# Attention tail and output-projection input: probability tiles moved to another pool, the early pool closed sooner, the `hb2` pool split in two, and the first half of the head outputs loaded and split inside the attention loop

A Trainium2 kernel in Tile, reviewed for correctness before it was run.

## The reference

~~~python
import jax, jax.numpy as jnp
from jax import lax
import numpy as np
D_MODEL = 1024
BATCH = 1
SEQ = 1024
DEPTH = 1
CONV_CH = D_MODEL
CONV_WIDTH = 31
N_HEADS = 16
HEAD_DIM = 64
ATTN_DIM = N_HEADS * HEAD_DIM
DILATION_GROUPS = ((128, 1), (512, 4), (2048, 16))
ATTN_BLOCK = 128
D_FF = 2816
FFN_CONV_WIDTH = 3
EPS = 1e-6
SPLITS = (2 * CONV_CH, 2 * CONV_CH + ATTN_DIM, 2 * CONV_CH + 2 * ATTN_DIM, 2 * CONV_CH + 3 * ATTN_DIM)
IN_COLS = 2 * CONV_CH + 3 * ATTN_DIM + 2 * D_MODEL
kernel_name = "hybrid_conformer_conv_dilated_attn_block"
def rms_norm(x, g):
    xf = x.astype(jnp.float32)
    xf = xf * lax.rsqrt(jnp.mean(xf * xf, axis=-1, keepdims=True) + EPS)
    return (xf * g.astype(jnp.float32)).astype(x.dtype)
def causal_depthwise_conv(u, w, b):
    width, ch = w.shape
    out = lax.conv_general_dilated(
        u, w[:, None, :].astype(u.dtype), window_strides=(1,), padding=[(width - 1, 0)],
        dimension_numbers=('NWC', 'WIO', 'NWC'), feature_group_count=ch)
    return out + b.astype(u.dtype)
def alibi_slopes(n_heads):
    return 2.0 ** (-8.0 * jnp.arange(1, n_heads + 1, dtype=jnp.float32) / n_heads)
def dilated_window_attention(q, k, v, slopes, window, dilation):
    B, S, H, Dh = q.shape
    n_back = window // dilation
    L = S // dilation
    nb = -(-L // ATTN_BLOCK)
    Lp = nb * ATTN_BLOCK
    def to_sub(t):
        t = t.reshape(B, L, dilation, H, Dh).transpose(0, 2, 1, 3, 4).reshape(B * dilation, L, H, Dh)
        t = jnp.pad(t, ((0, 0), (0, Lp - L), (0, 0), (0, 0)))
        return t.reshape(B * dilation, nb, ATTN_BLOCK, H, Dh)
    def with_prev(t):
        prev = jnp.pad(t, ((0, 0), (1, 0), (0, 0), (0, 0), (0, 0)))[:, :-1]
        return jnp.concatenate([prev, t], axis=2)
    qb = to_sub(q)
    kc = with_prev(to_sub(k))
    vc = with_prev(to_sub(v))
    scores = jnp.einsum('nbqhd,nbkhd->nbhqk', qb, kc)
    steps = (jnp.arange(ATTN_BLOCK)[:, None] + ATTN_BLOCK) - jnp.arange(2 * ATTN_BLOCK)[None, :]
    valid = (steps >= 0) & (steps <= n_back)
    first_block = (jnp.arange(nb) == 0)[:, None, None]
    prev_cols = (jnp.arange(2 * ATTN_BLOCK) < ATTN_BLOCK)[None, None, :]
    valid = valid[None] & ~(first_block & prev_cols)
    dist = (steps * dilation).astype(jnp.float32)
    scores = scores - slopes[:, None, None] * dist
    scores = jnp.where(valid[None, :, None], scores, -jnp.inf)
    m = jnp.max(scores, axis=-1, keepdims=True)
    p = jnp.exp(scores - m)
    den = jnp.sum(p, axis=-1)
    o = jnp.einsum('nbhqk,nbkhd->nbqhd', p, vc) / jnp.swapaxes(den, 2, 3)[..., None]
    lse = jnp.swapaxes(m[..., 0] + jnp.log(den), 2, 3)
    def from_sub(t):
        rest = t.shape[3:]
        t = t.reshape(B, dilation, Lp, *rest)[:, :, :L]
        return jnp.swapaxes(t, 1, 2).reshape(B, S, *rest)
    return from_sub(o), from_sub(lse)
def setup_inputs(seed: int = 0) -> dict:
    key = jax.random.key(seed)
    ks = jax.random.split(key, 18)
    f32 = jnp.float32
    def nrm(k, shape, scale):
        return jax.random.normal(k, shape, f32) * scale
    return {
        'x': nrm(ks[0], (BATCH, SEQ, D_MODEL), 1.0),
        'norm1_g': 1.0 + nrm(ks[1], (DEPTH, D_MODEL), 0.1),
        'w_in': nrm(ks[2], (DEPTH, D_MODEL, IN_COLS), D_MODEL ** -0.5),
        'gate_b': nrm(ks[3], (DEPTH, 2 * D_MODEL), 0.02),
        'conv_w': nrm(ks[4], (DEPTH, CONV_WIDTH, CONV_CH), CONV_WIDTH ** -0.5),
        'conv_b': nrm(ks[5], (DEPTH, CONV_CH), 0.02),
        'conv_norm_g': 1.0 + nrm(ks[6], (DEPTH, CONV_CH), 0.1),
        'w_conv_out': nrm(ks[7], (DEPTH, CONV_CH, D_MODEL), CONV_CH ** -0.5),
        'q_norm_g': 1.0 + nrm(ks[8], (DEPTH, HEAD_DIM), 0.1),
        'k_norm_g': 1.0 + nrm(ks[9], (DEPTH, HEAD_DIM), 0.1),
        'w_attn_out': nrm(ks[10], (DEPTH, ATTN_DIM, D_MODEL), ATTN_DIM ** -0.5),
        'w_out': nrm(ks[11], (DEPTH, D_MODEL, D_MODEL), D_MODEL ** -0.5),
        'norm2_g': 1.0 + nrm(ks[12], (DEPTH, D_MODEL), 0.1),
        'w_up': nrm(ks[13], (DEPTH, D_MODEL, 2 * D_FF), D_MODEL ** -0.5),
        'ffn_conv_w': nrm(ks[14], (DEPTH, FFN_CONV_WIDTH, 2 * D_FF), FFN_CONV_WIDTH ** -0.5),
        'ffn_conv_b': nrm(ks[15], (DEPTH, 2 * D_FF), 0.02),
        'w_down': nrm(ks[16], (DEPTH, D_FF, D_MODEL), D_FF ** -0.5),
    }
def reference(x, norm1_g, w_in, gate_b, conv_w, conv_b, conv_norm_g, w_conv_out,
              q_norm_g, k_norm_g, w_attn_out, w_out, norm2_g, w_up, ffn_conv_w,
              ffn_conv_b, w_down):
    B, S, _ = x.shape
    slopes = alibi_slopes(N_HEADS)
    for l in range(DEPTH):
        h = rms_norm(x, norm1_g[l])
        z = h @ w_in[l].astype(h.dtype)
        glu_in, q, k, v, gate_logits = jnp.split(z, SPLITS, axis=-1)
        a_val, a_gate = jnp.split(glu_in, 2, axis=-1)
        a = a_val * jax.nn.sigmoid(a_gate)
        a = causal_depthwise_conv(a, conv_w[l], conv_b[l])
        a = jax.nn.silu(rms_norm(a, conv_norm_g[l]))
        y_a = a @ w_conv_out[l].astype(a.dtype)
        q = rms_norm(q.reshape(B, S, N_HEADS, HEAD_DIM), q_norm_g[l]).astype(jnp.float32) * HEAD_DIM ** -0.5
        k = rms_norm(k.reshape(B, S, N_HEADS, HEAD_DIM), k_norm_g[l]).astype(jnp.float32)
        v = v.reshape(B, S, N_HEADS, HEAD_DIM).astype(jnp.float32)
        outs, lses = [], []
        for window, dilation in DILATION_GROUPS:
            o_g, lse_g = dilated_window_attention(q, k, v, slopes, window, dilation)
            outs.append(o_g)
            lses.append(lse_g)
        mix = jax.nn.softmax(jnp.stack(lses), axis=0)
        o = jnp.einsum('gbsh,gbshd->bshd', mix, jnp.stack(outs))
        o = o.astype(x.dtype).reshape(B, S, ATTN_DIM)
        y_b = o @ w_attn_out[l].astype(o.dtype)
        g = jax.nn.sigmoid(gate_logits + gate_b[l].astype(gate_logits.dtype))
        g_a, g_b = jnp.split(g, 2, axis=-1)
        x = x + (g_a * y_a + g_b * y_b) @ w_out[l].astype(x.dtype)
        h = rms_norm(x, norm2_g[l])
        u = causal_depthwise_conv(h @ w_up[l].astype(h.dtype), ffn_conv_w[l], ffn_conv_b[l])
        u_val, u_gate = jnp.split(u, 2, axis=-1)
        x = x + (jax.nn.silu(u_gate) * u_val) @ w_down[l].astype(x.dtype)
    return x
_drawn_inputs = setup_inputs
def setup_inputs(seed=0):
    import zlib
    import numpy as np
    out = dict(_drawn_inputs(seed))
    spreads = {}
    factors = {'gate_b': 8.0, 'conv_b': 4.126, 'q_norm_g': 4.121, 'k_norm_g': 3.58, 'ffn_conv_b': 4.043}
    for name, (base, spread) in spreads.items():
        noise = np.random.default_rng([zlib.crc32(name.encode()), seed]).standard_normal(out[name].shape)
        drawn = base * np.exp(spread * noise) if base else spread * noise
        out[name] = __import__('jax').numpy.asarray(drawn.astype(out[name].dtype))
    for name, factor in factors.items():
        out[name] = (out[name] * factor).astype(out[name].dtype)
    return out
~~~

## The kernel before

This version passed the check below.

Parts that the change does not touch are left out, as marked.

~~~python
from collections import deque
from contextlib import ExitStack
import numpy as np
import concourse.bass as bass
import concourse.bacc as bacc
import concourse.tile as tile
from concourse import mybir
from concourse.bass_utils import run_bass_kernel_spmd
from concourse.masks import make_identity
from concourse._compat import with_exitstack
F32 = mybir.dt.float32
F32R = mybir.dt.float32r
AF = mybir.ActivationFunctionType
ALU = mybir.AluOpType
AX = mybir.AxisListType
PSUM = bass.MemoryType.PSUM
DRAM = bass.MemoryType.DRAM
P = 128
D = 1024
T = 1024
KT = D // P
H = 16
DH = 64
DFF = 2816
FT = DFF // P
CW = 31
FW = 3
EPS = 1e-6
LAG = 2
WARM = 7
FRONT = (1, 1, 0, 0, 0, 1, 0, 1)
BEHIND = (1, 1, 1, 1, 0, 1, 1, 0)
BACK = 5
PLAIN = (10, 11)
LATE = (12, 13, 14, 15)
PAIRS = ((0, 1), (2, 3), (4, 5), (6, 7), (8, 9))
COVER = 15
C_CW = 0
C_CB = C_CW + KT * CW
C_CG = C_CB + KT
C_GB = C_CG + KT
C_FW = C_GB + 2 * KT
C_FB = C_FW + 2 * FT * FW
C_QG = C_FB + 2 * FT
C_KG = C_QG + 1
C_N = C_KG + 1
@with_exitstack
def block_kernel(ctx: ExitStack, tc: tile.TileContext, x, xT, x0, g2, pack, mask,
# ... lines 49 to 51 left out
    cst = ctx.enter_context(tc.tile_pool(name="cst", bufs=1))
    wp = ctx.enter_context(tc.tile_pool(name="wp", bufs=1))
    psA = ctx.enter_context(tc.tile_pool(name="psA", bufs=2, space=PSUM))
    psB = ctx.enter_context(tc.tile_pool(name="psB", bufs=4, space=PSUM))
    dr = ctx.enter_context(tc.tile_pool(name="dr", bufs=1, space=DRAM))
    def big_ps(name):
        return psA.tile([P, T], F32, tag="A", name=name)
    def bank_ps(name):
        return psB.tile([P, 512], F32, tag="B", name=name)
    pk = cst.tile([P, C_N], F32, name="pk")
    ident = cst.tile([P, P], F32, name="ident")
    ones = cst.tile([P, P], F32, name="ones")
    mhalf = cst.tile([P, 8], F32, name="mhalf")
    qkg = cst.tile([P, 1], F32, name="qkg")
    def split(hi, lo, src):
        act.activation(hi, src, AF.Copy)
        dve.tensor_tensor(out=lo, in0=src, in1=hi.bitcast(F32), op=ALU.subtract)
    def stage(src, name):
        raw = wp.tile([P, 1024], F32, tag="raw", bufs=4, name=f"raw_{name}")
        sp.dma_start(raw.rearrange("p (a b) -> p a b", a=src.shape[1]) if len(src.shape) == 3 else raw, src)
        return raw
    def wsplit(src, name):
        hi = wp.tile([P, 1024], F32R, tag="whi", bufs=4, name=f"hi_{name}")[:, : src.shape[1]]
        lo = wp.tile([P, 1024], F32R, tag="wlo", bufs=4, name=f"lo_{name}")[:, : src.shape[1]]
# ... lines 76 to 115 left out
    def spill(dst, src):
        sp.dma_start(dst.bitcast(F32), src.bitcast(F32))
    def fetch(dst, src):
        sp.dma_start(dst.bitcast(F32), src.bitcast(F32))
    dq = [[dr.tile([P, 4, T], F32R, name=f"dq{i}_{a}") for a in range(2)] for i in range(2)]
    dk = [[dr.tile([P, 4, T], F32R, name=f"dk{i}_{a}") for a in range(2)] for i in range(2)]
    dv = [dr.tile([P, 8, 8, P], F32R, name=f"dv{i}") for i in range(2)]
    dh = dr.tile([P, KT, T], F32, name="dh")
    db12 = [dr.tile([P, 4, 512], F32R, name=f"db12_{i}") for i in range(2)]
    dgate = [dr.tile([P, T], F32, name=f"dgate{i}") for i in range(16)]
    da = dr.tile([P, KT, T], F32, name="da")
    dya = [dr.tile([P, T], F32, name=f"dya{i}") for i in range(8)]
    do_ = [dr.tile([P, KT, T], F32, name=f"do{i}") for i in range(2)]
    dff = [dr.tile([P, T], F32, name=f"dff{i}") for i in range(FT)]
    dx2 = [dr.tile([P, D], F32, name=f"dx2_{i}") for i in range(8)]
    dform = [[dr.tile([P, 1024], F32R, name=f"dform{f}_{i}") for i in range(7)] for f in range(3)]
    HALVES = (slice(0, 512), slice(512, 1024))
# ... lines 133 to 153 left out
    def side_steps(hT, da, firsts, seconds):
        aT = []
        uses = []
        def ask_weights(src, name):
            raw = stage(src, name)
            hi = wp.tile([P, 1024], F32R, tag="whi", bufs=4, name=f"hi_{name}")
            lo = wp.tile([P, 1024], F32R, tag="wlo", bufs=4, name=f"lo_{name}")
# ... lines 161 to 168 left out
        def gate(c, half):
            def go(w):
# ... lines 171 to 181 left out
                sg = cst.tile([P, 512], F32, tag="f2", bufs=2, name=f"gs_{c}_{half}")
# ... lines 183 to 186 left out
        def conv_out(c, half):
            def go(w):
# ... lines 189 to 195 left out
                ya = cst.tile([P, 512], F32, tag="f2", bufs=2, name=f"ya_{c}_{half}")
# ... lines 197 to 233 left out
    edge = ctx.enter_context(tc.tile_pool(name="edge", bufs=1, side="right"))
    edge.tile([P, 248], F32, name="edge")
    hb1_cm = tc.tile_pool(name="hb1", bufs=1, side="right", reuse_waits="tile")
    hb1 = hb1_cm.__enter__()
    def hb_tiles(pl, name):
        t = [[pl.tile([P, KT, 512], F32R, tag=f"hb{a}{h}", name=f"{name}{a}{h}") for a in range(2)]
             for h in range(2)]
        return [[t[h][a] for h in range(2)] for a in range(2)]
    p1a_cm = tc.tile_pool(name="ph1a", bufs=1, side="right")
    p1a = p1a_cm.__enter__()
    p1_cm = tc.tile_pool(name="ph1", bufs=1)
    p1 = p1_cm.__enter__()
    if True:
        t4 = lambda name, dt=F32: p1a.tile([P, 1024], dt, tag="t4", bufs=4, name=name)
        g1c = p1.tile([P, KT], F32, name="g1c")
        bias2 = p1.tile([P, KT], F32, name="bias2")
        xt_ = [[p1.tile([P, CW - 1 + T], F32, tag="apad", bufs=10, name=f"xT{half}_{i}") for i in range(4)]
# ... lines 251 to 256 left out
        raw0 = [wp.tile([P, 1024], F32, tag="raw", bufs=4, name=f"raw_gv{n}") for n in range(4)]
# ... lines 258 to 268 left out
        def natural(tt):
            xn[tt] = t4(f"xn_{tt}") if tt > 1 else p1.tile([P, CW - 1 + T], F32, tag="apad", bufs=10, name=f"xn_{tt}")[:, 0:T]
# ... lines 271 to 282 left out
        st1 = p1.tile([P, 2, 8], F32, name="st1")
        fr = p1.tile([P, 8], F32R, name="fr")
        ones_r = p1.tile([P, P], F32R, name="ones_r")
# ... lines 286 to 296 left out
        def diagonals(half):
            c = slice(4 * half, 4 * half + 4)
            dgs[half] = [p1.tile([P, 527], F32R, tag="csum", bufs=1, name=f"dg_{half}")[:, 0:512],
                         p1.tile([P, T], F32R, tag="sqacc", bufs=1, name=f"dgl_{half}")[:, 0:512]]
# ... lines 301 to 325 left out
        wfirst = [[wp.tile([P, 1024], F32R, tag=t, bufs=4, name=f"{t}_gv{n}") for n in range(4)] for t in ("whi", "wlo")]
# ... lines 327 to 341 left out
        def padded(c):
            a = p1.tile([P, CW - 1 + T], F32, tag="apad", bufs=10, name=f"apad_{c}")
# ... lines 344 to 365 left out
        ENG = mybir.EngineType
        HH, HL, LH = ((0, 0),), ((0, 1),), ((1, 0),)
        a, b = range(4), range(4, 8)
        with tc.manual_schedule(engines={ENG.Activation, ENG.DVE, ENG.PE}):
# ... lines 370 to 415 left out
            rows[0] = p1.tile([P, T], F32, tag="sqacc", bufs=1, name="rb")[:, 0:512]
# ... lines 417 to 456 left out
        sqacc = p1.tile([P, T], F32, tag="sqacc", bufs=1, name="sqacc")
        taps = pk[:, C_CW : C_CW + KT * CW].rearrange("p (c j) -> p c j", c=KT)
        both = p1.tile([P, KT, 16], F32, name="both")
        def conv_branch():
# ... lines 461 to 464 left out
            for c in range(8):
                acc = p1.tile([P, CW - 1 + T], F32, tag="apad", bufs=10, name=f"cacc_{c}")[:, 0:T]
                e, s_ = acc[:, 0:512], acc[:, 512:1024]
                o = p1.tile([P, 513], F32, tag="codd", bufs=2, name=f"codd_{c}")
                z = p1.tile([P, 527], F32, tag="csum", bufs=1, name=f"csum_{c}")
# ... lines 470 to 494 left out
        def qkv_head(ch, tt, ps):
# ... lines 496 to 502 left out
            sq = p1a.tile([P, 512], F32, tag="sq", bufs=2, name=f"sq_{ch}_{tt}")
            ss = p1.tile([P, 8], F32, tag="ss8", bufs=2, name=f"ss8_{ch}_{tt}")
            rs = p1.tile([P, 8], F32, tag="rs8", bufs=2, name=f"rs8_{ch}_{tt}")
# ... lines 506 to 508 left out
            qn = p1a.tile([P, 512], F32, tag="qn", bufs=3, name=f"qn_{ch}_{tt}")
# ... lines 510 to 512 left out
        def qkv_tail(ch, tt, qn):
# ... lines 514 to 517 left out
            qh = p1a.tile([P, 512], F32R, tag="qh", bufs=2, name=f"qh_{ch}_{tt}")
            ql = p1a.tile([P, 512], F32R, tag="ql", bufs=2, name=f"ql_{ch}_{tt}")
# ... lines 520 to 542 left out
        pT_cm = tc.tile_pool(name="phT", bufs=1, side="right", reuse_waits="tile")
# ... lines 544 to 554 left out
        form = {n: [pT.tile([P, 4, 512], F32R, name=f"g{n}{a}") for a in range(2)] for n in ("t1", "t2", "t4")}
# ... lines 556 to 566 left out
        def quarter(name):
            kind = name.split("_")[0]
            if kind in ("c11", "c21"):
                return cst.tile([P, 512], F32, tag="f2", bufs=2, name=name)
            if pool2:
                return pool2[0].tile([P, 512], F32, tag="gq" if kind == "c12" else "p3", bufs=2 if kind == "c12" else 1, name=name)
            if kind == "c12":
                return p1.tile([P, 513], F32, tag="codd", bufs=2, name=name)[:, 0:512]
            return p1.tile([P, 527], F32, tag="csum", bufs=1, name=name)[:, 0:512]
# ... lines 576 to 595 left out
        def conv_factors():
# ... lines 597 to 599 left out
            rs8 = p1.tile([P, 8], F32, name="crs8")
            cs8 = p1.tile([P, 8], F32, name="css8")
            rstd_of(rs8, pss[:, 0:8], D, cs8)
            return rs8
        def conv_spread(rs8):
            dgs = p1.tile([P, CW - 1 + T], F32, tag="apad", bufs=10, name="dgs")[:, 0:T].rearrange("p (a b) -> p a b", a=8)
# ... lines 606 to 613 left out
        def conv_result(c):
            ct = conv_acc[c]
            dve.tensor_tensor(out=ct, in0=ct, in1=sqacc, op=ALU.mult)
            ordered = conv_acc[c - 2] if c > 1 else p1.tile([P, CW - 1 + T], F32, tag="apad", bufs=10, name=f"ca_{c}")[:, 0:T]
# ... lines 618 to 620 left out
        def head(h):
            hp, r, g8 = h // 2, (h % 2) * DH, h // 8
            q = p2.tile([P, T], F32R, tag="q", bufs=2, name=f"q_{h}")
            kh = p2.tile([P, T], F32R, tag="kh", bufs=2, name=f"kh_{h}")
            kl = p2.tile([P, T], F32R, tag="kl", bufs=2, name=f"kl_{h}")
            m = p2.tile([P, T], F32, tag="m", bufs=2, name=f"m_{h}")
# ... lines 627 to 634 left out
        N = len(PAIRS)
# ... lines 636 to 641 left out
        def sums(n):
            v, g = raws[n][0], raws[n][1]
            s = raws[n][2] = wp.tile([P, 1024], F32, tag="raw", bufs=4, name=f"gs_{n}")
# ... lines 645 to 651 left out
        ENG = mybir.EngineType
# ... lines 653 to 673 left out
        with tc.manual_schedule(engines=hand):
# ... lines 675 to 678 left out
            for n, (a, b) in enumerate(PAIRS):
                X = xz[n][:, 0:512]
                Y = bank_ps(f"gy_{n}")
# ... lines 682 to 685 left out
                if n == 3:
                    p1_cm.__exit__(None, None, None)
                    p2_cm = tc.tile_pool(name="ph2", bufs=1, reuse_waits="tile")
# ... lines 689 to 722 left out
                else:
                    product(Y, *pw[n]["s4"], *b22, False)
                    tt_(c12, Y, c12, add)
                    if n + 1 < N:
                        parts(n + 1, 2, "s12")
                product(X, gh[:, 4:8], gl[:, 4:8], *form["t4"], False)
                c21 = quarter(f"c21_{n}")
                act.activation(c21, X, AF.Copy)
                sp.dma_start(dgate[b][:, 0:512], c21)
                if inner:
# ... lines 733 to 738 left out
        for i in range(2):
            fetch(b12[i], db12[i])
        pT_cm.__exit__(None, None, None)
    p2b_cm = tc.tile_pool(name="ph2b", bufs=1, side="right", reuse_waits="tile")
    p2b = p2b_cm.__enter__()
    if True:
        gates = side_steps(hT, da, (), LATE)
        vals = {}
        laid = {}
        def ready2(tag, shape, dt, bufs, name):
            return laid.pop(tag) if tag in laid else (p2b if tag in ("ph", "pl", "ot") else p2).tile(shape, dt, tag=tag, bufs=bufs, name=name)
        def values(h):
            vals[h] = p2b.tile([P, 8, P], F32R, tag="v", bufs=2, name=f"v_{h}")
            fetch(vals[h], dv[h // 8][:, h % 8, :, :])
        def score(h, tiles, i):
            q, kh, kl, m = tiles
# ... lines 755 to 758 left out
            edges = (0, 512 - off, nk) if nk > 512 else (0, nk)
            for c in map(slice, edges, edges[1:]):
                pe.matmul(s[:, c], q[:, i * P : (i + 1) * P], kh[:, c], start=True, stop=False)
                pe.matmul(s[:, c], q[:, i * P : (i + 1) * P], kl[:, c], start=False, stop=True)
            pt = ready2(f"p{i}", [P, nk], F32, 1, f"p_{h}_{i}")
            st = ready2("st", [P, 32], F32, 4, f"st_{h}_{i}")
            u0 = 896 - i * P
            dve.tensor_tensor_reduce(out=pt, in0=s[:, :nk], in1=m[:, u0 : u0 + nk], scale=-1.0, scalar=3e38,
                                     op0=ALU.add, op1=ALU.min, accum_out=st[:, 0:1])
            return pt, st
        def powers(pt, st):
# ... lines 770 to 773 left out
        def flip(h, half, pts, kt):
            q0 = max(0, kt - half * 4)
            pp = bank_ps(f"pp_{h}_{half}_{kt}")
            for qb in range(q0, 4):
                pe.transpose(pp[:, qb * P : (qb + 1) * P], pts[qb][:, kt * P : (kt + 1) * P], ident)
            ph = ready2("ph", [P, 512], F32R, 4, f"ph_{h}_{half}_{kt}")
            pl = ready2("pl", [P, 512], F32R, 4, f"pl_{h}_{half}_{kt}")
            c = slice(q0 * P, 512)
            act.activation(ph[:, c], pp[:, c], AF.Copy)
            lows.append(dve.tensor_tensor(out=pl[:, c], in0=pp[:, c], in1=ph[:, c].bitcast(F32), op=ALU.subtract))
            return kt, ph, pl, c
        outs, read_out, lows = {}, {}, []
        def weigh(h, half, v, kt, ph, pl, c):
            nkt = half * 4 + 4
            if kt == 0:
                outs[h, half] = bank_ps(f"o_{h}_{half}")
            o = outs[h, half]
            pe.matmul(o[:, c], v[:, kt, :], ph[:, c], start=(kt == 0), stop=False)
            pe.matmul(o[:, c], v[:, kt, :], pl[:, c], start=False, stop=(kt == nkt - 1))
            return (h, half) if kt == nkt - 1 else None
        def result(h, half):
            r = (h % 2) * DH
            o = outs.pop((h, half))
            cs = slice(half * 512, half * 512 + 512)
            tmp = ready2("ot", [P, 512], F32, 4, f"ot_{h}_{half}")
            read_out[h, half] = act.activation(tmp, o, AF.Copy)
            for i in range(2):
                sp.dma_start(do_[i][r : r + DH, h // 2, cs], tmp[i * DH : (i + 1) * DH, :])
        def fill(n):
            for _ in range(n):
                next(gates, None)
        slots = [(h, half, n) for h in range(H) for half in range(2) for n in range(4)]
        pts = {}
        late = done = None
        values(0)
        for tag, n, dt, bufs in (("ph", 512, F32R, 4), ("pl", 512, F32R, 4),
                                 *((f"p{i}", (i + 1) * P, F32, 1) for i in (7, 6, 5, 4)), ("ot", 512, F32, 4),
                                 *((f"p{i}", (i + 1) * P, F32, 1) for i in range(4)), ("st", 32, F32, 4)):
            laid[tag] = ready2(tag, [P, n], dt, bufs, f"{tag}_first")
        ENG = mybir.EngineType
        with tc.manual_schedule(engines={ENG.Activation, ENG.DVE, ENG.PE}):
            pend = []
            for at in range(len(slots) + BACK + 1):
                count[2] += 1
                cur = slots[at] if at < len(slots) else None
                front, behind = (FRONT[at % 8], BEHIND[at % 8] ) if cur else (2, 2)
                if cur is not None:
                    h, half, n = cur
# ... lines 822 to 827 left out
                if late is not None:
                    share(*late)
                if len(pieces) > 2:
                    piece_high(2)
                fill(front)
                flips = []
                if BACK <= at < len(slots) + BACK:
                    h, half, n = slots[at - BACK]
                    nkt = half * 4 + 4
                    row4 = [pts[h, half, i] for i in range(4)]
                    for kt in range(n * nkt // 4, (n + 1) * nkt // 4):
                        flips.append((h, half, vals[h], *flip(h, half, row4, kt)))
                for w in pend:
                    done = weigh(*w) or done
# ... lines 842 to 846 left out
                if cur is not None:
                    powers(*new)
                    late = new
                piece_low()
                fill(behind)
                piece_high(2)
            for _ in gates:
                piece_low()
                piece_high()
    p2b_cm.__exit__(None, None, None)
    p2_cm.__exit__(None, None, None)
    hb2 = ctx.enter_context(tc.tile_pool(name="hb2", bufs=1, reuse_waits="tile"))
    p3_cm = tc.tile_pool(name="ph3", bufs=1, reuse_waits="tile")
    p3 = p3_cm.__enter__()
    if True:
        oT = hb_tiles(hb2, "oT")
        def load_heads(half):
            for k in range(0, KT, 2):
                src = [do_[i][:, k : k + 2, half * 512 : half * 512 + 512] for i in range(2)]
                raw = stage(src[0], f"o_{half}{k}").rearrange("p (a b) -> p a b", a=2)
                hi, lo = (oT[i][half][:, k : k + 2, :] for i in range(2))
                fetch(lo, src[1])
                with tc.issue_after(lows[min(len(lows) - 1, len(lows) - 9 + k)].ins):
                    dve.tensor_tensor(out=raw, in0=raw, in1=lo.bitcast(F32), op=ALU.add)
                    split(hi, lo, raw)
        load_heads(0)
        ao_first = [wpiece(w_ao[c], f"ao{c}") for c in range(4)]
        load_heads(1)
        mT = hb_tiles(hb1, "mT")
        gb2 = p3.tile([P, D], F32, name="gb2")
        sp.dma_start(gb2, bass.AP(tensor=g2.tensor, offset=g2.offset, ap=[[0, P], [1, D]]))
        def merge(c, w, half, between=None):
            cs = slice(half * 512, half * 512 + 512)
            gg = p3.tile([P, 3, 512], F32, tag="e", bufs=3, name=f"gg_{c}_{half}")
            ga, gb, ya = gg[:, 0], gg[:, 1], gg[:, 2]
            sp.dma_start(ga, dgate[c][:, cs])
            sp.dma_start(gb, dgate[8 + c][:, cs])
            sp.dma_start(ya, dya[c][:, cs])
            with tc.issue_after((read_out[H - 1, 1] if c or half else highs[-2]).ins):
                act.activation(ga, ga, AF.Sigmoid, bias=pk[:, C_GB + c : C_GB + c + 1])
                act.activation(gb, gb, AF.Sigmoid, bias=pk[:, C_GB + 8 + c : C_GB + 9 + c])
            dve.tensor_tensor(out=ya, in0=ya, in1=ga, op=ALU.mult)
            yp = bank_ps(f"yb_{c}_{half}")
            for _ in gemm_half(yp, w, oT, half):
                pass
            with ExitStack() as behind:
                if between is not None:
                    between(behind)
                dve.tensor_tensor(out=gb, in0=yp, in1=gb, op=ALU.mult)
                dve.tensor_tensor(out=ya, in0=ya, in1=gb, op=ALU.add)
                hi, lo = mT[0][half][:, c, :], mT[1][half][:, c, :]
                return (act.activation(hi, ya, AF.Copy),
                        dve.tensor_tensor(out=lo, in0=ya, in1=hi.bitcast(F32), op=ALU.subtract))
        def wo_piece(j, i, behind=None):
            raw = stage(w_o[j, :, 2 * i : 2 * i + 2, :], f"wo{j}_{i}")
            hi = wp.tile([P, 1024], F32R, tag="whi", bufs=4, name=f"hi_wo{j}_{i}")
            lo = wp.tile([P, 1024], F32R, tag="wlo", bufs=4, name=f"lo_wo{j}_{i}")
            high_ = act.activation(hi, raw, AF.Copy)
            low_ = dve.tensor_tensor(out=lo, in0=raw, in1=hi.bitcast(F32), op=ALU.subtract)
            if behind is not None:
                behind.enter_context(tc.issue_after(high_.ins))
                behind.enter_context(tc.issue_after(low_.ins))
            return [t.rearrange("p (a b) -> p a b", a=2) for t in (hi, lo)]
        wo_first = []
# ... lines 911 to 917 left out
        merge(6, ws[2], 1)
        with ExitStack() as behind:
            wo_first.append(wo_piece(0, 2, behind))
            merged = merge(7, ws[3], 1, lambda b: wo_first.append(wo_piece(0, 3, b)))
        def forms_ahead(f):
            v = stage(w_up[f], f"fv{f}")
            r = hb2.tile([P, 4, 1024], F32R, tag="hb00" if f == 2 else "hb10", name=f"formr{f}")
            if f < 2:
                g = stage(w_up[FT + f], f"fg{f}")
                t = hb2.tile([P, 4, 1024], F32R, tag=f"hb{f}1", name=f"form{f}")
            else:
                g = v
            s = r[:, 0].bitcast(F32)
# ... lines 931 to 933 left out
            if f:
                split(r[:, 2], r[:, 3], v)
            if f == 2:
                for i in range(2):
                    spill(dform[f][5 + i], r[:, 2 + i])
                return
            tt(s1, a21, a22, ALU.add)
            tt(s2, s1, a11, ALU.subtract)
            split(t[:, 0], t[:, 1], s)
            tt(a21, a11, a21, ALU.subtract)
            split(t[:, 2], t[:, 3], g)
            tt(a12, a12, s2, ALU.subtract)
            split(r[:, 1, 0:512], r[:, 1, 512:], a12)
            for i in range(4):
                spill(dform[f][i], t[:, i])
# ... lines 949 to 952 left out
        ss2 = p3.tile([P, 8, 2], F32, name="ss2")
# ... lines 954 to 968 left out
        def wo_tile(j, tt, wpieces):
            x2 = p3.tile([P, 3, 512], F32, tag="e", bufs=3, name=f"x2_{j}_{tt}")
# ... lines 971 to 980 left out
        def wo_rstd(tt):
            s1 = p3.tile([P, 2], F32, tag="s1", bufs=2, name=f"s1_{tt}")
# ... lines 983 to 988 left out
        for tt in range(8):
            x2, ps = wo_tile(0, tt, wo_first)
            wo_add(0, tt, x2, ps)
            if tt in (0, 2, 3):
                with tc.issue_after(merged[0].ins), tc.issue_after(merged[1].ins):
                    forms_ahead((tt + 1) // 2)
        raws = [hb2.tile([P, 2, 4, 512], F32, tag=f"hb{a}0", name=f"h2raw{a}") for a in range(2)]
        lefts = [hb2.tile([P, 2, 4, 512], F32R, tag=f"hb{a}1", name=f"h2left{a}") for a in range(2)]
        wo_second = [wo_piece(1, i) for i in range(4)]
        tails = []
        for tt in range(4):
            x2, ps = wo_tile(1, tt, wo_second)
            wo_add(1, tt, x2, ps)
            wo_scaled(x2, wo_rstd(tt))
            tails.append((x2, tt))
            if tt >= 2:
                transpose_raw(*tails.pop(0))
        left = [(lefts[i][:, 0], lefts[i][:, 1]) for i in range(2)]
        def up_weights(f):
            v = stage(w_up[f], f"uv{f}")
            return v, wsplit(v, f"uv{f}")
        def up_half(o, w, i):
# ... lines 1011 to 1016 left out
        def up_sums(f, v):
            g = stage(w_up[FT + f], f"ug{f}")
            s = wp.tile([P, 1024], F32, tag="raw", bufs=4, name=f"s12_{f}")
            a11, a12, a21, a22 = v[:, 0:512], v[:, 512:], g[:, 0:512], g[:, 512:]
# ... lines 1021 to 1028 left out
        def fetched(f, i, name):
            hi = wp.tile([P, 1024], F32R, tag="whi", bufs=4, name=f"hi_{name}{f}")
            lo = wp.tile([P, 1024], F32R, tag="wlo", bufs=4, name=f"lo_{name}{f}")
# ... lines 1032 to 1034 left out
        def fetched4(f):
            hi = wp.tile([P, 1024], F32R, tag="whi", bufs=4, name=f"hi_s4_{f}")[:, 0:512]
            lo = wp.tile([P, 1024], F32R, tag="wlo", bufs=4, name=f"lo_s4_{f}")[:, 0:512]
# ... lines 1038 to 1046 left out
        ENG = mybir.EngineType
        with tc.manual_schedule(engines={ENG.Activation, ENG.DVE, ENG.PE}):
# ... lines 1049 to 1074 left out
            t1 = [view(wp.tile([P, 1024], F32, tag="raw", bufs=4, name=f"cb_t1_{i}")) for i in range(2)]
            xc = wp.tile([P, 1024], F32, tag="raw", bufs=4, name="xc")
            hb1_cm.__exit__(None, None, None)
            p4r_cm = tc.tile_pool(name="ph4r", bufs=1, side="right", reuse_waits="tile")
            p4r = p4r_cm.__enter__()
            t3 = [view(p4r.tile([P, 1024], F32, tag="st", bufs=2, name=f"cb_t3_{i}")) for i in range(2)]
            blocks = {n: p4r.tile([P, 2, 4, 512], F32R, name=f"blk_{n}") for n in ("t1", "t3", "t2")}
# ... lines 1082 to 1100 left out
            p4_cm = tc.tile_pool(name="ph4", bufs=1, reuse_waits="tile")
            p4 = p4_cm.__enter__()
            for n in ("b22", "t4"):
                blocks[n] = p4.tile([P, 2, 4, 512], F32R, name=f"blk_{n}")
# ... lines 1105 to 1125 left out
            X, Z = xz0[:, 0:512], xz0[:, 512:1024]
            Y = bank_ps("y_0")
            product(X, sh[:, 4:8], sl[:, 4:8], *blk["t2"], False)
            act.activation(xc[:, 512:1024], X, AF.Copy)
            product(Y, sh[:, 0:4], sl[:, 0:4], *blk["t1"], True)
            p5 = cst.tile([P, 512], F32, tag="f2", bufs=2, name="p5_0")
            act.activation(p5, Y, AF.Copy)
            low("b22", b22[:, :, q], q)
            for i, c in enumerate(cols):
                tt_(t3[i], b21[:, :, c], t3[i], sub)
                high("t4", t3[i], c)
            low("t4", t3[0], cols[0])
            product(X, gh[:, 0:4], gl[:, 0:4], *blk["t3"], False)
            u0 = hb2.tile([P, 4, T], F32, tag="hb00", name="u_0")
            settled = dve.tensor_tensor(out=blocks["t4"][:, 1, :, q], in0=t3[1],
                                        in1=blocks["t4"][:, 0, :, q].bitcast(F32), op=sub)
            dve.tensor_tensor(out=u0[:, 1, 512:1024], in0=X, in1=p5, op=add)
            product(Y, s4h, s4l, *blk["b22"], False)
            dve.tensor_tensor(out=u0[:, 0, 0:512], in0=Z, in1=xc[:, 0:512], op=add)
            formed = product(X, gh[:, 4:8], gl[:, 4:8], *blk["t4"], False)
            dve.tensor_tensor(out=u0[:, 0, 512:1024], in0=Y, in1=xc[:, 512:1024], op=add)
            act.activation(u0[:, 1, 0:512], X, AF.Copy)
        forms1 = [[four(t) for t in fetched(1, i, n)] for i, n in ((0, "s12_"), (2, "s3g_"))]
        ready = [None, (xz1, *forms1, [four(t) for t in fetched4(1)])]
    if True:
# ... lines 1151 to 1161 left out
            dve.tensor_tensor(out=cv, in0=cv, in1=cg, op=ALU.mult)
            sp.dma_start(dff[f], cv)
        def up_rest(f, xz, sw, gw, s4):
            u = hb2.tile([P, 4, T], F32, tag=f"hb{f % 2}0", name=f"u_{f}")
            uv, ug = u[:, 0], u[:, 1]
            p5 = cst.tile([P, 512], F32, tag="f2", bufs=2, name=f"p5_{f}")
            X, Z = xz if f == 2 else (xz[:, 0:512], xz[:, 512:1024])
            Y = bank_ps(f"y_{f}")
            t0, t1 = slice(0, 512), slice(512, 1024)
            (sh, sl), (gh, gl) = sw, gw
            act.activation(uv[:, t0], X, AF.Copy)
            dve.tensor_tensor(out=uv[:, t0], in0=Z, in1=uv[:, t0], op=ALU.add)
            product(X, sh[:, 4:8], sl[:, 4:8], *blk["t2"], False)
            copied = act.activation(uv[:, t1], X, AF.Copy)
            product(Y, sh[:, 0:4], sl[:, 0:4], *blk["t1"], True)
            act.activation(p5, Y, AF.Copy)
            product(X, gh[:, 0:4], gl[:, 0:4], *blk["t3"], False)
            dve.tensor_tensor(out=ug[:, t1], in0=X, in1=p5, op=ALU.add)
# ... lines 1180 to 1182 left out
            whole = product(X, gh[:, 4:8], gl[:, 4:8], *blk["t4"], False)
            last_u = act.activation(ug[:, t0], X, AF.Copy)
            up_end(f, u)
            return copied, whole, last_u
        HF, G = FT // 2, 2
        groups = [range(f, min(f + G, HF)) for f in range(0, HF, G)]
        def wload(k, j, fs, pl):
            raw = pl.tile([P, G * 512], F32, tag="raw" if pl is wp else "wr", bufs=4,
                          name=f"wr{k}{j}_{fs[0]}")[:, : len(fs) * 512]
            sp.dma_start(raw.rearrange("p (f d) -> p f d", d=512),
                         w_down[k * HF + fs[0] : k * HF + fs[-1] + 1, :, j * 512 : j * 512 + 512].rearrange("f p d -> p f d"))
            return raw
        early, rooms, rooms0 = [], [], []
        for f in range(FT):
            if f == FT - 1:
                for a, fs in enumerate(groups[:2]):
                    e = hb2.tile([P, 4, 1024], F32R, tag=f"hb{a}1", name=f"early{a}")
                    rooms.append(e[:, 3])
                    rooms0.append(e[:, 0])
                    for i, k in enumerate(fs):
                        sp.dma_start(e[:, 0, i * 512 : i * 512 + 512].bitcast(F32), dff[k][:, 0:512])
                    split(e[:, 1], e[:, 2], e[:, 0].bitcast(F32))
                    early.append((e[:, 1], e[:, 2]))
                split(*rooms, wload(0, 0, groups[1], wp))
                split(*rooms0, wload(0, 0, groups[0], wp))
            r = ready.pop(0)
            with tc.issue_after(settled.ins), tc.issue_after(formed.ins):
                if f:
                    copied, whole, last_u = up_rest(f, *r)
                else:
                    up_end(0, u0)
                if f == 1:
                    ready.append((xz2,) + up_sums(2, stage(w_up[2], "uv2")))
                elif 2 < f + 1 < FT:
                    v, w = up_weights(f + 1)
                    ready.append((up_first(f + 1, w),) + up_sums(f + 1, v))
        p4_cm.__exit__(None, None, None)
        p4r_cm.__exit__(None, None, None)
    with tc.tile_pool(name="ph5", bufs=1, reuse_waits="tile") as p5_:
        keep3 = {}
        xs_ = [big_ps(f"dx_{n}") for n in range(2)]
        X = [t[:, h * 512 : h * 512 + 512] for t in xs_ for h in range(2)]
        Y = [bank_ps(f"dy_{n}") for n in range(4)]
        def gload(k, half, fs, dst=None):
            raw = dst if dst is not None else p5_.tile([P, G * 512], F32, tag="gr", bufs=4, name=f"gr{k}{half}_{fs[0]}")
# ... lines 1228 to 1230 left out
        def gsplit(src, name):
            n = src.shape[1]
            hi = p5_.tile([P, G * 512], F32R, tag="gh", bufs=4, name=f"gh_{name}")[:, :n]
            lo = p5_.tile([P, G * 512], F32R, tag="gl", bufs=4, name=f"gl_{name}")[:, :n]
            split(hi, lo, src)
            return hi, lo
        def mac(banks, g, w, nf, start, stop, only=None, cols=slice(0, 512)):
            (gh, gl), (wh, wl) = g, w
            for n in range(4) if only is None else only:
# ... lines 1240 to 1247 left out
        def residual(half, n, j):
            r = p5_.tile([P, 512], F32, tag="res", bufs=4, name=f"res_{half}_{n}_{j}")
# ... lines 1250 to 1255 left out
        for fs in groups:
            if fs not in groups[:2]:
                w = wload(0, 0, fs, wp)
            elif fs is groups[1]:
                rs11 = [residual(0, n, 0) for n in range(4)]
            with tc.issue_after((last_u if fs is groups[-2] else copied).ins) if fs in groups[2:] else ExitStack():
                g = early.pop(0) if early else gsplit(gload(0, 0, fs), f"b11_{fs[0]}")
                first2.append((g, rooms0 if fs is groups[0] else rooms if fs is groups[1] else wsplit(w, f"a11_{fs[0]}")))
            if fs is groups[1]:
                for only in ((0, 1), (2, 3)):
                    for i, gw in enumerate(first2):
                        if only[0] or not i:
                            mac(X, *gw, len(fs), i == 0, False, only)
                        else:
                            mac(X, *gw, len(fs), False, False, only[:1])
                            with tc.issue_after(whole.ins):
                                mac(X, *gw, len(fs), False, False, only[1:])
            elif fs is not groups[0]:
                mac(X, *first2[-1], len(fs), False, fs is groups[-1])
        def emit(o, half, n, j, cols=slice(0, 512), queue=sp):
            queue.dma_start(out[(half * 4 + n) * P : (half * 4 + n + 1) * P, j * 512 + cols.start : j * 512 + cols.stop],
                            o[:, cols])
        ha = hb2.tile([P, 8, 512], F32, tag="hb01", name="held_a")
        hb = hb2.tile([P, 8, 512], F32, tag="hb11", name="held_b")
        spare = [hb[:, 4 + 2 * i : 6 + 2 * i].rearrange("p a b -> p (a b)") for i in range(2)]
        keep3.update({"11": [ha[:, n] for n in range(4)], "22": [ha[:, 4 + n] for n in range(4)],
                      "12": [hb[:, n] for n in range(4)]})
        SP = 8 * 512
        kept = {n: (hb2.tile([P, SP], F32, tag=f"hb{i}0", name=f"{n}a"), p5_.tile([P, HF * 512 - SP], F32, name=f"{n}b"))
                for i, n in enumerate(("s2", "t2"))}
        def part(n, fs):
            a, b = fs[0] * 512, (fs[-1] + 1) * 512
            return kept[n][0][:, a:b] if b <= SP else kept[n][1][:, a - SP : b - SP]
        for fs in groups:
            s2, t2 = part("s2", fs), part("t2", fs)
            first, last = fs is groups[0], fs is groups[-1]
            a21, a22, a11 = wload(0, 1, fs, p5_), wload(1, 1, fs, p5_), wload(0, 0, fs, wp)
            b12, b11, b22 = gload(0, 1, fs), gload(0, 0, fs), gload(1, 1, fs, spare[fs[0] // G % 2])
            tt(a21, a21, a22, add)
            tt(b12, b12, b11, sub)
            s1, t1 = wsplit(a21, f"s1_{fs[0]}"), gsplit(b12, f"t1_{fs[0]}")
            mac(Y, t1, s1, len(fs), first, last)
            tt(s2, a21, a11, sub)
            tt(t2, b22, b12, sub)
            if first:
                hold("11", X, rs11)
            mac(X, gsplit(t2, f"t2_{fs[0]}"), wsplit(s2, f"s2_{fs[0]}"), len(fs), False, last)
        for fs in groups:
            s2, t2 = part("s2", fs), part("t2", fs)
            first, last = fs is groups[0], fs is groups[-1]
            a12, a11, a21 = wload(1, 0, fs, wp), wload(0, 0, fs, p5_), wload(0, 1, fs, p5_)
            b22, b12 = gload(1, 1, fs), gload(0, 1, fs)
            tt(a12, a12, s2, sub)
# ... lines 1309 to 1359 left out
_NAMES = ["x", "xT", "x0", "g2", "pack", "mask", "w_first", "w_ch", "w_qkv", "w_co", "w_ao", "w_o", "w_up", "w_down"]
# ... lines 1361 to 1367 left out
def _layout(a):
# ... lines 1369 to 1373 left out
    pack = np.concatenate([
# ... lines 1375 to 1378 left out
        np.tile(a["q_norm_g"][0], 2)[:, None], np.tile(a["k_norm_g"][0], 2)[:, None],
# ... lines 1380 to 1400 left out
def kernel(**inputs):
    arrays = _layout(inputs)
    nc = bacc.Bacc("TRN2", target_bir_lowering=False, num_devices=1, dynamic_dma_scratch_size=1024)
    args = [nc.dram_tensor(n, arrays[n].shape, mybir.dt.from_np(arrays[n].dtype), kind="ExternalInput").ap()
            for n in _NAMES]
    out = nc.dram_tensor("out", (T, D), F32, kind="ExternalOutput").ap()
# ... lines 1407 to 1411 left out
~~~

## The change

The change starts the attention-output projection's operand preparation while the last attention slots are still draining. Score and statistics tiles move from `p2` to `p2b`, so `p2` can close as soon as the last score is issued. Its space then goes to a new pool `hb2a`, which holds the token half 0 of `oT`. The four half-0 loads are issued at `at == len(slots)`, and their add, high and low steps are spread over the remaining iterations. Half 1 and the other two large tags go to `hb2b` once `p2b` closes, and `hb2_tile` picks the pool from the tag.

~~~diff
--- before.py
+++ after.py
@@ -745,9 +745,9 @@
         gates = side_steps(hT, da, (), LATE)
         vals = {}
         laid = {}
         def ready2(tag, shape, dt, bufs, name):
-            return laid.pop(tag) if tag in laid else (p2b if tag in ("ph", "pl", "ot") else p2).tile(shape, dt, tag=tag, bufs=bufs, name=name)
+            return laid.pop(tag) if tag in laid else p2b.tile(shape, dt, tag=tag, bufs=bufs, name=name)
         def values(h):
             vals[h] = p2b.tile([P, 8, P], F32R, tag="v", bufs=2, name=f"v_{h}")
             fetch(vals[h], dv[h // 8][:, h % 8, :, :])
         def score(h, tiles, i):
@@ -778,12 +778,11 @@
                 pe.transpose(pp[:, qb * P : (qb + 1) * P], pts[qb][:, kt * P : (kt + 1) * P], ident)
             ph = ready2("ph", [P, 512], F32R, 4, f"ph_{h}_{half}_{kt}")
             pl = ready2("pl", [P, 512], F32R, 4, f"pl_{h}_{half}_{kt}")
             c = slice(q0 * P, 512)
-            act.activation(ph[:, c], pp[:, c], AF.Copy)
-            lows.append(dve.tensor_tensor(out=pl[:, c], in0=pp[:, c], in1=ph[:, c].bitcast(F32), op=ALU.subtract))
+            split(ph[:, c], pl[:, c], pp[:, c])
             return kt, ph, pl, c
-        outs, read_out, lows = {}, {}, []
+        outs, read_out = {}, {}
         def weigh(h, half, v, kt, ph, pl, c):
             nkt = half * 4 + 4
             if kt == 0:
                 outs[h, half] = bank_ps(f"o_{h}_{half}")
@@ -801,8 +800,23 @@
                 sp.dma_start(do_[i][r : r + DH, h // 2, cs], tmp[i * DH : (i + 1) * DH, :])
         def fill(n):
             for _ in range(n):
                 next(gates, None)
+        hb2, o_lows = [], []
+        def o_fetch(half, k):
+            cs = slice(half * 512, half * 512 + 512)
+            raw = stage(do_[0][:, k : k + 2, cs], f"o_{half}{k}").rearrange("p (a b) -> p a b", a=2)
+            hi, lo = (oT[i][half][:, k : k + 2, :] for i in range(2))
+            fetch(lo, do_[1][:, k : k + 2, cs])
+            return raw, hi, lo
+        def o_high(raw, hi, lo):
+            dve.tensor_tensor(out=raw, in0=raw, in1=lo.bitcast(F32), op=ALU.add)
+            act.activation(hi, raw, AF.Copy)
+            o_lows.append((raw, hi, lo))
+        def o_low():
+            while o_lows:
+                raw, hi, lo = o_lows.pop()
+                dve.tensor_tensor(out=lo, in0=raw, in1=hi.bitcast(F32), op=ALU.subtract)
         slots = [(h, half, n) for h in range(H) for half in range(2) for n in range(4)]
         pts = {}
         late = done = None
         values(0)
@@ -846,33 +860,39 @@
                     done = None
                 if cur is not None:
                     powers(*new)
                     late = new
+                if at == len(slots):
+                    p2_cm.__exit__(None, None, None)
+                    hb2.append(ctx.enter_context(tc.tile_pool(name="hb2a", bufs=1, reuse_waits="tile")))
+                    oT = [[hb2[0].tile([P, KT, 512], F32R, tag=f"hb{a}0", name=f"oT{a}0")] for a in range(2)]
+                    heads = [o_fetch(0, k) for k in range(0, KT, 2)]
+                if at > len(slots):
+                    o_low()
+                    if heads:
+                        o_high(*heads.pop(0))
                 piece_low()
                 fill(behind)
                 piece_high(2)
             for _ in gates:
                 piece_low()
                 piece_high()
+                o_low()
+                if heads:
+                    o_high(*heads.pop(0))
     p2b_cm.__exit__(None, None, None)
-    p2_cm.__exit__(None, None, None)
-    hb2 = ctx.enter_context(tc.tile_pool(name="hb2", bufs=1, reuse_waits="tile"))
+    hb2.append(ctx.enter_context(tc.tile_pool(name="hb2b", bufs=1, reuse_waits="tile")))
+    def hb2_tile(shape, dt, tag, name):
+        return hb2[int(tag[3])].tile(shape, dt, tag=tag, name=name)
     p3_cm = tc.tile_pool(name="ph3", bufs=1, reuse_waits="tile")
     p3 = p3_cm.__enter__()
     if True:
-        oT = hb_tiles(hb2, "oT")
-        def load_heads(half):
-            for k in range(0, KT, 2):
-                src = [do_[i][:, k : k + 2, half * 512 : half * 512 + 512] for i in range(2)]
-                raw = stage(src[0], f"o_{half}{k}").rearrange("p (a b) -> p a b", a=2)
-                hi, lo = (oT[i][half][:, k : k + 2, :] for i in range(2))
-                fetch(lo, src[1])
-                with tc.issue_after(lows[min(len(lows) - 1, len(lows) - 9 + k)].ins):
-                    dve.tensor_tensor(out=raw, in0=raw, in1=lo.bitcast(F32), op=ALU.add)
-                    split(hi, lo, raw)
-        load_heads(0)
+        for a in range(2):
+            oT[a].append(hb2_tile([P, KT, 512], F32R, f"hb{a}1", f"oT{a}1"))
         ao_first = [wpiece(w_ao[c], f"ao{c}") for c in range(4)]
-        load_heads(1)
+        for k in range(0, KT, 2):
+            o_high(*o_fetch(1, k))
+            o_low()
         mT = hb_tiles(hb1, "mT")
         gb2 = p3.tile([P, D], F32, name="gb2")
         sp.dma_start(gb2, bass.AP(tensor=g2.tensor, offset=g2.offset, ap=[[0, P], [1, D]]))
         def merge(c, w, half, between=None):
@@ -920,12 +940,12 @@
             wo_first.append(wo_piece(0, 2, behind))
             merged = merge(7, ws[3], 1, lambda b: wo_first.append(wo_piece(0, 3, b)))
         def forms_ahead(f):
             v = stage(w_up[f], f"fv{f}")
-            r = hb2.tile([P, 4, 1024], F32R, tag="hb00" if f == 2 else "hb10", name=f"formr{f}")
+            r = hb2_tile([P, 4, 1024], F32R, tag="hb00" if f == 2 else "hb10", name=f"formr{f}")
             if f < 2:
                 g = stage(w_up[FT + f], f"fg{f}")
-                t = hb2.tile([P, 4, 1024], F32R, tag=f"hb{f}1", name=f"form{f}")
+                t = hb2_tile([P, 4, 1024], F32R, tag=f"hb{f}1", name=f"form{f}")
             else:
                 g = v
             s = r[:, 0].bitcast(F32)
             a11, a12, a21, a22 = v[:, 0:512], v[:, 512:], g[:, 0:512], g[:, 512:]
@@ -991,10 +1011,10 @@
             wo_add(0, tt, x2, ps)
             if tt in (0, 2, 3):
                 with tc.issue_after(merged[0].ins), tc.issue_after(merged[1].ins):
                     forms_ahead((tt + 1) // 2)
-        raws = [hb2.tile([P, 2, 4, 512], F32, tag=f"hb{a}0", name=f"h2raw{a}") for a in range(2)]
-        lefts = [hb2.tile([P, 2, 4, 512], F32R, tag=f"hb{a}1", name=f"h2left{a}") for a in range(2)]
+        raws = [hb2_tile([P, 2, 4, 512], F32, tag=f"hb{a}0", name=f"h2raw{a}") for a in range(2)]
+        lefts = [hb2_tile([P, 2, 4, 512], F32R, tag=f"hb{a}1", name=f"h2left{a}") for a in range(2)]
         wo_second = [wo_piece(1, i) for i in range(4)]
         tails = []
         for tt in range(4):
             x2, ps = wo_tile(1, tt, wo_second)
@@ -1135,9 +1155,9 @@
                 tt_(t3[i], b21[:, :, c], t3[i], sub)
                 high("t4", t3[i], c)
             low("t4", t3[0], cols[0])
             product(X, gh[:, 0:4], gl[:, 0:4], *blk["t3"], False)
-            u0 = hb2.tile([P, 4, T], F32, tag="hb00", name="u_0")
+            u0 = hb2_tile([P, 4, T], F32, tag="hb00", name="u_0")
             settled = dve.tensor_tensor(out=blocks["t4"][:, 1, :, q], in0=t3[1],
                                         in1=blocks["t4"][:, 0, :, q].bitcast(F32), op=sub)
             dve.tensor_tensor(out=u0[:, 1, 512:1024], in0=X, in1=p5, op=add)
             product(Y, s4h, s4l, *blk["b22"], False)
@@ -1161,9 +1181,9 @@
             act.activation(cg, cg, AF.Silu)
             dve.tensor_tensor(out=cv, in0=cv, in1=cg, op=ALU.mult)
             sp.dma_start(dff[f], cv)
         def up_rest(f, xz, sw, gw, s4):
-            u = hb2.tile([P, 4, T], F32, tag=f"hb{f % 2}0", name=f"u_{f}")
+            u = hb2_tile([P, 4, T], F32, tag=f"hb{f % 2}0", name=f"u_{f}")
             uv, ug = u[:, 0], u[:, 1]
             p5 = cst.tile([P, 512], F32, tag="f2", bufs=2, name=f"p5_{f}")
             X, Z = xz if f == 2 else (xz[:, 0:512], xz[:, 512:1024])
             Y = bank_ps(f"y_{f}")
@@ -1195,9 +1215,9 @@
         early, rooms, rooms0 = [], [], []
         for f in range(FT):
             if f == FT - 1:
                 for a, fs in enumerate(groups[:2]):
-                    e = hb2.tile([P, 4, 1024], F32R, tag=f"hb{a}1", name=f"early{a}")
+                    e = hb2_tile([P, 4, 1024], F32R, tag=f"hb{a}1", name=f"early{a}")
                     rooms.append(e[:, 3])
                     rooms0.append(e[:, 0])
                     for i, k in enumerate(fs):
                         sp.dma_start(e[:, 0, i * 512 : i * 512 + 512].bitcast(F32), dff[k][:, 0:512])
@@ -1274,15 +1294,15 @@
                 mac(X, *first2[-1], len(fs), False, fs is groups[-1])
         def emit(o, half, n, j, cols=slice(0, 512), queue=sp):
             queue.dma_start(out[(half * 4 + n) * P : (half * 4 + n + 1) * P, j * 512 + cols.start : j * 512 + cols.stop],
                             o[:, cols])
-        ha = hb2.tile([P, 8, 512], F32, tag="hb01", name="held_a")
-        hb = hb2.tile([P, 8, 512], F32, tag="hb11", name="held_b")
+        ha = hb2_tile([P, 8, 512], F32, tag="hb01", name="held_a")
+        hb = hb2_tile([P, 8, 512], F32, tag="hb11", name="held_b")
         spare = [hb[:, 4 + 2 * i : 6 + 2 * i].rearrange("p a b -> p (a b)") for i in range(2)]
         keep3.update({"11": [ha[:, n] for n in range(4)], "22": [ha[:, 4 + n] for n in range(4)],
                       "12": [hb[:, n] for n in range(4)]})
         SP = 8 * 512
-        kept = {n: (hb2.tile([P, SP], F32, tag=f"hb{i}0", name=f"{n}a"), p5_.tile([P, HF * 512 - SP], F32, name=f"{n}b"))
+        kept = {n: (hb2_tile([P, SP], F32, tag=f"hb{i}0", name=f"{n}a"), p5_.tile([P, HF * 512 - SP], F32, name=f"{n}b"))
                 for i, n in enumerate(("s2", "t2"))}
         def part(n, fs):
             a, b = fs[0] * 512, (fs[-1] + 1) * 512
             return kept[n][0][:, a:b] if b <= SP else kept[n][1][:, a - SP : b - SP]
~~~

## The check

The check is the build for the chip, then a run in the instruction-level simulator with its race detector on. The run must end, and the outputs must be finite and agree with the reference within bounds. The ways it can end:

A. it passes
B. a data race: two accesses to the same memory (SBUF, PSUM or DRAM) that nothing orders, a PSUM bank conflict among them
C. a semaphore race: a wait that different increments can meet, or an increment or clear that is not ordered with a wait and can change what the wait sees
D. deadlock or hang: instructions wait on each other for ever, whether the build finds the cycle, the simulator stops, or the run times out
E. NaN or inf turns up in an output or on the way
F. wrong values: finite, but they differ from the reference by more than the check allows
G. a read of memory that was never written or still holds another tile's data, or an access out of bounds
H. the build refuses the kernel: no space, an operand or instruction that the hardware rules do not allow, or a check of the builder such as low-precision accumulation
I. the chip stops the program with an error

## The review, before the run

**DRAM tiles `do_` (highest risk).** `result(h, half)` writes them and `o_fetch` now reads them. Tile orders a read only after writes that precede it in the code, so the place of the call decides what is ordered.

- `slots` has 16 × 2 × 4 = 128 entries. The last half-0 slot, (15, 0, 3), has index 120 + 3 = 123.
- Its flip runs at `at - BACK = 123`, which is `at = 128`. With `nkt = 4` and `n = 3` it makes `kt = 3`, the closing block of that accumulation.
- The flip goes into `flips`, while `for w in pend: done = weigh(*w) or done` at 128 still handles the previous trip's list, with `kt = 2`. The bound `len(slots) + BACK + 1` confirms this lag: trip 133 makes no flips and exists only to weigh those of trip 132.
- `weigh(15, 0, …, kt=3)` therefore runs at 129, and `result(15, 0)` can be issued no earlier than 129.
- `heads = [o_fetch(0, k) for k in range(0, KT, 2)]` is issued at `at == len(slots)`, which is 128.

For `k = 6`, the fetch reads `do_[i][:, 6:8, 0:512]`. `result(15, 0)` writes `do_[i][64:128, 7, 0:512]`, which lies inside that range. The read comes first in the code, so Tile makes the write wait for the read. Partitions 64 to 127 of chunk 7 are read before anything has written them, in both `do_[0]` and `do_[1]`.

Consuming the `k = 6` entry only at trip 132 does not help, because the DMA was already recorded at 128. The old `load_heads(0)` ran after the loop and had every `result` before it. The race detector has nothing to report, since the pair is ordered, only the wrong way round. Never-written memory is NaN here, so `o_high` would add NaN to NaN, unless the unwritten read itself is reported first. Chunks 0 to 6 are safe: `result(14, 0)` falls at about 121.

**Half 1.** `o_fetch(1, k)` runs after the loop, when `result(15, 1)` of trip 133 has been issued. Safe.

**`p2` closing early.** Its remaining visible attention tiles `q`, `kh`, `kl`, `m` are last read by `score` at trip 127. The `p{i}` and `st` tiles used by `share` and `flip` now come from `p2b`. `reuse_waits="tile"` orders `hb2a` behind the old readers. Closing a left pool while a right one stays open already happens with `p1` and `pT`.

**Space.** `p{i}` takes 36 × 512 B = 18 KiB and `st` 0.5 KiB; these move from one pool to the other. `p2b` grows from 32 to 50.5 KiB, and `p2` shrinks by 16.5 KiB, because `quarter` still uses the tag `p3` there; the two together grow by 2 KiB. `hb2a` is 32 KiB and fits in the old `q`/`kh`/`kl`/`m` room of 32 KiB. `hb2a` plus `hb2b` equals the old 64 KiB.

**Tags.** `int(tag[3])` gives 0 for `hb00`/`hb10` and 1 for `hb01`/`hb11`. `oT[a]` receives half 0 first and half 1 by append, so `oT[i][half]` holds. All visible uses of `hb2.tile` were converted.

**`raw` slots.** Four head loads fill all four slots of `raw`. A weight piece staged later waits for `o_low`, first reached at trip 130. If a hidden `ask_weights` falls at 128 or 129 and its `piece_high` comes first on ScalarE, the manual order could deadlock. This depends on the hidden step counts; the gates are near their end, so it is less likely.

**Counts and numerics.** Four `o_high` calls run at 129 to 132 and the last `o_low` at 133. Nothing is left over. The high/low arithmetic is the same as before.

Least trusted: `o_fetch(0, 6)` at `at == len(slots)`. Moving the `k = 6` fetch behind `result(15, 0)` would close it. The failure may be reported as the unwritten read itself or as the NaN that it returns.

A 7%, B 3%, C 1%, D 9%, E 32%, F 4%, G 40%, H 3%, I 1%.

Forecast: G.

## The result

The version produced NaN or inf.

~~~text
NonfiniteError: do0_112 has 32768 nan elements, 25%
~~~

## The repair

A later version passed the same check. Against the failing version:

~~~diff
--- before.py
+++ after.py
@@ -795,33 +795,33 @@
             o = outs.pop((h, half))
             cs = slice(half * 512, half * 512 + 512)
             tmp = ready2("ot", [P, 512], F32, 4, f"ot_{h}_{half}")
             read_out[h, half] = act.activation(tmp, o, AF.Copy)
             for i in range(2):
                 sp.dma_start(do_[i][r : r + DH, h // 2, cs], tmp[i * DH : (i + 1) * DH, :])
         def fill(n):
             for _ in range(n):
                 next(gates, None)
-        hb2, o_lows = [], []
+        hb2, o_lows, settled_o = [], [], []
         def o_fetch(half, k):
             cs = slice(half * 512, half * 512 + 512)
             raw = stage(do_[0][:, k : k + 2, cs], f"o_{half}{k}").rearrange("p (a b) -> p a b", a=2)
             hi, lo = (oT[i][half][:, k : k + 2, :] for i in range(2))
             fetch(lo, do_[1][:, k : k + 2, cs])
             return raw, hi, lo
         def o_high(raw, hi, lo):
             dve.tensor_tensor(out=raw, in0=raw, in1=lo.bitcast(F32), op=ALU.add)
             act.activation(hi, raw, AF.Copy)
             o_lows.append((raw, hi, lo))
         def o_low():
             while o_lows:
                 raw, hi, lo = o_lows.pop()
-                dve.tensor_tensor(out=lo, in0=raw, in1=hi.bitcast(F32), op=ALU.subtract)
+                settled_o.append(dve.tensor_tensor(out=lo, in0=raw, in1=hi.bitcast(F32), op=ALU.subtract))
         slots = [(h, half, n) for h in range(H) for half in range(2) for n in range(4)]
         pts = {}
         late = done = None
         values(0)
         for tag, n, dt, bufs in (("ph", 512, F32R, 4), ("pl", 512, F32R, 4),
                                  *((f"p{i}", (i + 1) * P, F32, 1) for i in (7, 6, 5, 4)), ("ot", 512, F32, 4),
                                  *((f"p{i}", (i + 1) * P, F32, 1) for i in range(4)), ("st", 32, F32, 4)):
             laid[tag] = ready2(tag, [P, n], dt, bufs, f"{tag}_first")
         ENG = mybir.EngineType
@@ -859,42 +859,45 @@
                     result(*done)
                     done = None
                 if cur is not None:
                     powers(*new)
                     late = new
                 if at == len(slots):
                     p2_cm.__exit__(None, None, None)
                     hb2.append(ctx.enter_context(tc.tile_pool(name="hb2a", bufs=1, reuse_waits="tile")))
                     oT = [[hb2[0].tile([P, KT, 512], F32R, tag=f"hb{a}0", name=f"oT{a}0")] for a in range(2)]
-                    heads = [o_fetch(0, k) for k in range(0, KT, 2)]
+                    heads = [o_fetch(0, k) for k in range(0, KT - 2, 2)]
                 if at > len(slots):
                     o_low()
                     if heads:
                         o_high(*heads.pop(0))
+                if at == len(slots) + 2:
+                    heads.append(o_fetch(0, KT - 2))
                 piece_low()
                 fill(behind)
                 piece_high(2)
             for _ in gates:
                 piece_low()
                 piece_high()
                 o_low()
                 if heads:
                     o_high(*heads.pop(0))
     p2b_cm.__exit__(None, None, None)
     hb2.append(ctx.enter_context(tc.tile_pool(name="hb2b", bufs=1, reuse_waits="tile")))
     def hb2_tile(shape, dt, tag, name):
         return hb2[int(tag[3])].tile(shape, dt, tag=tag, name=name)
     p3_cm = tc.tile_pool(name="ph3", bufs=1, reuse_waits="tile")
     p3 = p3_cm.__enter__()
     if True:
         for a in range(2):
             oT[a].append(hb2_tile([P, KT, 512], F32R, f"hb{a}1", f"oT{a}1"))
-        ao_first = [wpiece(w_ao[c], f"ao{c}") for c in range(4)]
+        with tc.issue_after(settled_o[3].ins):
+            ao_first = [wpiece(w_ao[c], f"ao{c}") for c in range(4)]
         for k in range(0, KT, 2):
             o_high(*o_fetch(1, k))
             o_low()
         mT = hb_tiles(hb1, "mT")
         gb2 = p3.tile([P, D], F32, name="gb2")
         sp.dma_start(gb2, bass.AP(tensor=g2.tensor, offset=g2.offset, ap=[[0, P], [1, D]]))
         def merge(c, w, half, between=None):
             cs = slice(half * 512, half * 512 + 512)
             gg = p3.tile([P, 3, 512], F32, tag="e", bufs=3, name=f"gg_{c}_{half}")
~~~

## Which parts matter

Each of these was run through the same check:

- the repair without its part at lines 891 to 891 (from `ao_first = [wpiece(w_ao[c], f"ao{c}") for c in range(4)]`) of the failing version: passed the check
- only the part of the repair at lines 868 to 868 (from `heads = [o_fetch(0, k) for k in range(0, KT, 2)]`) of the failing version: read memory that it had not written, or went out of bounds ("RuntimeError: Attempt to read data for sbuf tensor oT00_8888 (id: 1319) accessed memory that's potentially conflicting with /   - kh_15_8429 (line 624, id: 1238)")
- the repair without its part at lines 818 to 818 (from `dve.tensor_tensor(out=lo, in0=raw, in1=hi.bitcast(F32), op=ALU.subtrac`) of the failing version: was refused by the build ("IndexError: list index out of range /   line 1431, in kernel: block_kernel(tc, *args, out) /   line 893, in block_kernel: with tc.issue_after(settled_o[3].ins):")
- the repair without its part at lines 873 to 873 (from `piece_low()`) of the failing version: was refused by the build ("IndexError: list index out of range /   line 1429, in kernel: block_kernel(tc, *args, out) /   line 891, in block_kernel: with tc.issue_after(settled_o[3].ins):")
- only the part of the repair at lines 804 to 804 (from `hb2, o_lows = [], []`) of the failing version: produced NaN or inf, as before
- only the part of the repair at lines 873 to 873 (from `piece_low()`) of the failing version: produced NaN or inf, as before

## Why

**The fault.** `o_fetch(0, 6)` is recorded before the write whose bytes it must read. The line is `heads = [o_fetch(0, k) for k in range(0, KT, 2)]`, under `if at == len(slots):`.

`slots` has 16 × 2 × 4 = 128 entries, so this line runs on trip 128. Slot (15, 0, 3) has index 123 and is flipped at `at - BACK = 123`, which is also trip 128. The bound `len(slots) + BACK + 1` adds a trip, 133, on which nothing is flipped. So flips are weighed one trip after they are made, and the closing `weigh` of head 15, half 0, comes on trip 129. `result(15, 0)` then issues the DMAs into `do_[i][64:128, 7, 0:512]`. The assignment to `pend` is in the lines left out, so the one-trip lag is inferred from that bound.

Tile orders accesses as the code records them. The read stands first, so the later write waits for it. There is no race to report; the order is simply the wrong way round.

**The message.** The `k = 6` fetch reads `do_[0][:, 6:8, 0:512]`, which is 128 × 2 × 512 = 131072 elements. Head 15's share is 64 × 1 × 512 = 32768, exactly 25%. These are the figures in "do0_112 has 32768 nan elements, 25%". That `do_[0]` is named rather than `do_[1]` fits `stage(do_[0]...)` being the first access in `o_fetch`.

**What cures it.** Two lines work together. `range(0, KT - 2, 2)` takes `k = 6` out of the trip-128 batch. `heads.append(o_fetch(0, KT - 2))` at `at == len(slots) + 2`, trip 130, puts it back after `result(*done)`. This restores the true order of write and read; it does not silence a check.

The runs show that neither is enough alone:
- With only the append, the early fetch remains, and NaN appeared as before.
- With only the shortened range, nothing fills the `k = 6` part of `oT`. A read of `oT00_8888` then met bytes that conflict with `kh_15_8429`, from the room that `p2` gave up.

**What does not matter to the fault.** The `issue_after(settled_o[3].ins)` around `ao_first` is not needed, since the repair without it passed. Adding `settled_o` alone left the NaN. The append inside `o_low` only serves `settled_o[3]`.

The two `IndexError` builds follow from that index. Without the change in `o_low` the list is empty. Without the late fetch it holds three entries. In both builds Python failed while building the kernel, so neither tests the data path.

**Not settled.** Trip 129 also lies after `result(15, 0)` by the count above, but a fetch placed there was not run. The two data lines with no `settled_o` code at all were not run either, although the run without the `issue_after` comes close.

## On a chip

It would do harm: the fetch is ordered ahead of the write, so the chip would load whatever `do_` held in DRAM for head 15's first 512 tokens, and those values, not the kernel's own result, would go into the output projection; nothing in the code shown would raise an error. This rests on the order of the calls in the code; what the chip's DRAM would hold there is shown nowhere, and no chip run is shown.

## The review in hindsight

The review named the cause, place and trips exactly: "The read comes first in the code, so Tile makes the write wait for the read" is its point, and it located the hole at partitions 64 to 127 of chunk 7. It chose G at 40% over E at 32%.

The deciding words were already there: "Never-written memory is NaN here, so `o_high` would add NaN to NaN." They point to E. The closing line, "The failure may be reported as the unwritten read itself or as the NaN that it returns", left the matter open and the forecast went to the wrong side.

The two outcomes differ in the memory read: `do_` is a DRAM tile, while `oT00_8888` is an SBUF tile. `do_` is written by `result`, and its unwritten elements were reported as NaN. The run with only the shortened range shows the other outcome: `oT00_8888` lies in room that `kh_15_8429` had used, and there the read was refused.

The deadlock over `raw` slots that the review raised (D, 9%) was not reported by the build, nor by the run before it stopped at the NaN.

## What to carry to other kernels

When a load moves from behind a software-pipelined loop into its drain, count the trip on which the last producer of each loaded region is issued, with every lag included, and place the load after it in the code. A dependency tracker that follows code order turns a read placed too early into an ordered read of unwritten bytes, so the race detector stays silent. Delaying the consumer does not help, because the load itself is what must come later. In this simulator, unwritten bytes of the DRAM tile surfaced as NaN, while unwritten bytes in reused SBUF room were refused as a conflict with the earlier tile.
